# A change to a kernel

A Trainium2 kernel in raw Bass. Each change is traced through the code before it is run; then its result is given, and at the end why.

## The inputs

From the reference program:

~~~python
D_MODEL = 1024
BATCH = 1
SEQ = 256
DEPTH = 1
MEM_LEN = 256
EPS = 1e-6
CHUNK = 64
SSD_D_INNER = D_MODEL
SSD_HEAD_DIM = 64
SSD_HEADS = SSD_D_INNER // SSD_HEAD_DIM
SSD_GROUPS = 2
SSD_STATE = 128
SSD_CONV = 4
SSD_CONV_CH = SSD_D_INNER + 2 * SSD_GROUPS * SSD_STATE
DT_MIN = 1e-3
DT_MAX = 1e-1
GLA_HEADS = 4
GLA_DK = D_MODEL // 2
GLA_DV = D_MODEL
GLA_HEAD_K = GLA_DK // GLA_HEADS
GLA_HEAD_V = GLA_DV // GLA_HEADS
GLA_GATE_RANK = 16
GLA_TAU = 16.0
XATTN_HEADS = 4
XATTN_HEAD_DIM = D_MODEL // XATTN_HEADS
D_FF = -((-8 * D_MODEL) // (3 * 256)) * 256
IN_SIZES = (SSD_D_INNER, SSD_CONV_CH, SSD_HEADS,
            GLA_DK, GLA_DK, GLA_DV, GLA_DV, GLA_GATE_RANK,
            D_MODEL, D_MODEL)
IN_WIDTH = sum(IN_SIZES)
DEPTH_2 = 2
N_META = 16
N_MIXERS = 2
SB_HEADS = 16
SB_HEAD_DIM = D_MODEL // SB_HEADS
Q_BLOCK = 128
LRU_WIDTH = D_MODEL
LRU_BLOCKS = 8
LRU_BLOCK_DIM = LRU_WIDTH // LRU_BLOCKS
CONV_WIDTH = 4
LRU_C = 8.0
D_FF_2 = 4 * D_MODEL
def setup_inputs(seed=0):
    out = dict(first_inputs(seed))
    for name, value in second_inputs(seed + 1).items():
        if name != "x":
            out[name + "_2"] = value
    return out
def setup_inputs(seed=0):
    import zlib
    import numpy as np
    out = dict(_drawn_inputs(seed))
    spreads = {}
    factors = {'ssd_conv_b': 3.063,
     'ssd_norm': 4.524,
     'gla_b_a': 8.0,
     'gla_norm': 7.939,
     'norm_xattn': 8.0,
     'norm_mem': 8.0,
     'norm_ffn': 3.404,
     'norm_mix_2': 3.08,
     'lru_conv_b_2': 23.107,
     'lru_b_rg_2': 114.941,
     'lru_b_ig_2': 29.187,
     'norm_final_2': 23.511,
     'norm_mlp_2': 4.298}
    for name, (base, spread) in spreads.items():
        noise = np.random.default_rng([zlib.crc32(name.encode()), seed]).standard_normal(out[name].shape)
        drawn = base * np.exp(spread * noise) if base else spread * noise
        out[name] = __import__('jax').numpy.asarray(drawn.astype(out[name].dtype))
    for name, factor in factors.items():
        out[name] = (out[name] * factor).astype(out[name].dtype)
    return out
~~~

## The kernel

This version passes the check below. Parts that the changes do not touch are left out, as marked.

~~~python
from contextlib import ExitStack
import concourse.bass as bass
from concourse import mybir
P = 128
F32 = mybir.dt.float32
F32R = mybir.dt.float32r
BF16 = mybir.dt.bfloat16
ALU = mybir.AluOpType
ACT = mybir.ActivationFunctionType
AX = mybir.AxisListType.X
D = 1024
KB = D // P
T1 = 256
META = 16
T2 = T1 + META
EPS = 1e-6
CHUNK = 64
NCH = T1 // CHUNK
SSD_HEADS = 16
# ... lines 20 to 36 left out
OUTS = {}
_u = _e = 0
for _name, _n, _o in PHASES:
    UNITS[_name], OUTS[_name] = (_u, _n), _e
    _u += _n
# ... lines 42 to 51 stand in the diff
          ("lru", 8), ("mlp1", 8), ("fin2", 8), ("convw", 48), ("convb", 12), ("dskip", 8),
          ("ssdn", 8), ("glan", 2), ("glab", 4), ("dtb", 1), ("alog", 1), ("lconvw", 32),
          ("lconvb", 8), ("brg", 8), ("big", 8), ("lam", 8)]
PC = {}
_c = 0
for _name, _n in PARAMS:
# ... lines 58 to 71 stand in the diff
    return t[:, bass.ds(b, 1), lo:hi].rearrange("p o n -> p (o n)")
def col(t, c):
    if isinstance(c, int):
        return t[:, c:c + 1]
    return t[:, bass.ds(c, 1)]
def blocks_kernel(nc, w, wsmall, wa2, par, xT, memT, metaT, out):
    with ExitStack() as ctx:
        def sb(name, shape, dt=F32, stack=ctx):
            return stack.enter_context(nc.sbuf_tensor(name, shape, dt))
        def sem(name):
            return ctx.enter_context(nc.semaphore(name))
# ... lines 83 to 88 left out
        yh = sb("yh", [P, KB, T2], F32R)
        yl = sb("yl", [P, KB, T2], F32R)
        sq = sb("sq", [P, KB, T2])
        pr = sb("pr", [P, NPAR])
# ... lines 93 to 107 left out
        halfc = small[:, 0:60]
        expa = small[0:16, 60:61]
        dec = small[:, 64:80].rearrange("p (h c) -> p h c", h=4)
        s1 = ExitStack()
        convin = sb("convin", [P, 12, 3 + T1], stack=s1)
        xc = sb("xc", [P, 12, T1], stack=s1)
        qf = sb("qf", [P, 4, T1], stack=s1)
        kf = sb("kf", [P, 4, T1], stack=s1)
        kt = sb("kt", [P, 4, T1], stack=s1)
        bcn = sb("bcn", [P, 4, T1], stack=s1)
        etmp = sb("etmp", [P, 4, T1], stack=s1)
        khk = sb("khk", [P, 2, 512], stack=s1)
# ... lines 120 to 133 left out
        wa = bcn[:, :, :].rearrange("p a b -> p (a b)")[:, 0:512]
# ... lines 135 to 147 stand in the diff
        memsq = sb("memsq", [P, KB, T1], stack=s2)
# ... lines 149 to 175 left out
        recin = sb("recin", [P, KB, 3 + T2], stack=s5)
        uu = sb("uu", [P, KB, T2], stack=s5)
# ... lines 178 to 185 left out
        acc = ctx.enter_context(nc.psum_tensor("acc", [P, 4, 512], F32))
        mix = ctx.enter_context(nc.psum_tensor("mix", [P, 4, 512], F32))
        zbank = [mix[:, 0, :], mix[:, 1, :], mix[:, 3, :], acc[:, 0, :]]
        obank = [mix[:, 2, :], acc[:, 1, :]]
        MISCB = 3
        landed = [sem(f"landed{j}") for j in range(RING)]
        hi_ready, lo_ready, unit_done = sem("hi_ready"), sem("lo_ready"), sem("unit_done")
        evacuated = [sem(f"evacuated{j}") for j in range(4)]
        misc_ready, misc_free = sem("misc_ready"), sem("misc_free")
        head_ready, head_free = sem("head_ready"), sem("head_free")
        y_ready, y_free = sem("y_ready"), sem("y_free")
# ... lines 197 to 203 left out
        conv_step, conv_th, conv_out = sem("conv_step"), sem("conv_th"), sem("conv_out")
        dt_step, dt_act = sem("dt_step"), sem("dt_act")
        gla_step, gla_act = sem("gla_step"), sem("gla_act")
        M_ready, att_sel = sem("M_ready"), sem("att_sel")
        n_sq, n_r, n_y, o_step = sem("n_sq"), sem("n_r"), sem("n_y"), sem("o_step")
        yh_ready, yl_ready, merged = sem("yh_ready"), sem("yl_ready"), sem("merged")
# ... lines 210 to 215 left out
        lru_step, lru_act, lru_done, uh_ready, ul_ready, lru_zero, lam_step = [sem(n) for n in
# ... lines 217 to 234 left out
        def _(pool):
# ... lines 236 to 238 left out
            pool.memset(convin[:, :, 0:3], 0.0).then_inc(consts, 1)
            pool.memset(kt[:, :, :], 1.0).then_inc(consts, 1)
# ... lines 241 to 247 left out
            pool.affine_select(out=tri[:, :], in_=tri[:, :], compare_op=ALU.is_ge, fill=0.0, base=0,
# ... lines 249 to 254 stand in the diff
                pool.affine_select(out=a, in_=a, compare_op=ALU.is_ge, fill=0.0, base=0,
                                   pattern=[[0, 4], [1, P]], channel_multiplier=-1).then_inc(att_sel, 1)
                pool.wait_ge(att_sel, 2 * t + 1)
# ... lines 258 to 263 stand in the diff
            pool.memset(bmask[:, :], 0.0).then_inc(sbmask, 1)
            pool.wait_ge(sbmask, 3)
            for at, n in ((0, T2), (T2, T2 - P), (2 * T2 - P, META)):
                for tile, fill in ((nmask, 0.0), (bmask, -BIG)):
                    pool.affine_select(out=tile[:, at:at + n], in_=tile[:, at:at + n], compare_op=ALU.is_gt,
                                       fill=fill, base=0, pattern=[[1, n]], channel_multiplier=-1)\
# ... lines 270 to 275 stand in the diff
                nc.tensor.matmul(dst, whi[:, slot, n, :], rh, start=first, stop=False)
# ... lines 277 to 296 left out
            def token_pair(phase, m, ah, al, tiles):
# ... lines 298 to 300 left out
                for t, (at, n) in enumerate(tiles):
# ... lines 302 to 305 left out
                    for k in range(KB):
                        nc.tensor.matmul(dst, ah[:, k, at:at + n], whi[:, s:s + 2, k, :], start=k == 0, stop=False)
                        nc.tensor.matmul(dst, ah[:, k, at:at + n], wlo[:, s:s + 2, k, :], start=False, stop=False)
                        last = nc.tensor.matmul(dst, al[:, k, at:at + n], whi[:, s:s + 2, k, :],
# ... lines 310 to 318 stand in the diff
                    pe.wait_ge(src_ready, base + b + 1)
                    last = nc.tensor.matmul(dst[:, 0:T], mean1024[:, :], src[:, b, 0:T], start=b == 0, stop=b == KB - 1)
                for t, (at, n) in enumerate(tiles):
# ... lines 322 to 324 left out
                last.then_inc(misc_ready, 1)
# ... lines 326 to 353 left out
            def cb(grp):
# ... lines 355 to 357 left out
                nc.tensor.matmul(dst[:, 256:384], xc[:, 8 + grp, P:2 * P], xc[:, 10 + grp, P:2 * P],
                                 start=True, stop=True).then_inc(misc_ready, 1)
            def x_by_token(n):
                t, hf = divmod(n, 2)
                dst = misc_bank(f"xt{n}")
                for i in range(4):
                    last = nc.tensor.transpose(dst[:, P * i:P * i + P], xc[:, 4 * hf + i, P * t:P * t + P], ident[:, :])
                last.then_inc(misc_ready, 1)
# ... lines 366 to 371 stand in the diff
                nc.tensor.matmul(dst[:, 0:P], identb[:, :], bigm[:, :], start=False, stop=False)
                nc.tensor.matmul(dst[:, 256:384], identb[:, :], bigm[:, :], start=False, stop=True)\
                    .then_inc(head_ready, 1)
# ... lines 375 to 380 stand in the diff
                    nc.tensor.matmul(mix[po:po + 64, 2, 0:256], xk_[:, 0, 64 * h:64 * h + 64], L[:, buf, 0:256],
                                     start=True, stop=False)
                    last = nc.tensor.matmul(mix[po:po + 64, 2, P:256], xk_[:, 1, 64 * h:64 * h + 64],
                                            L[:, buf, 256:384], start=False, stop=True)
                last.then_inc(y_ready, 1)
            def kh_by_token(t):
                dst = misc_bank(f"kht{t}")
                pe.wait_ge(gla_step, 6)
# ... lines 389 to 391 left out
            def gla_scores(t):
# ... lines 393 to 396 left out
                last.then_inc(misc_ready, 1)
            def chunk_update(n):
                c, hp = divmod(n, 2)
                po = CHUNK * (c % 2)
                dst = misc_bank(f"u{n}")
                for i in range(2):
                    h = 2 * hp + i
                    last = nc.tensor.matmul(dst[:, 256 * i:256 * i + 256], khk[po:po + CHUNK, c // 2, P * h:P * h + P],
                                            vt[po:po + CHUNK, c // 2, 256 * h:256 * h + 256], start=True, stop=True)
# ... lines 406 to 411 stand in the diff
                    vc = 256 * h + P * vb
                    for t in range(2):
                        nc.tensor.matmul(dst[:, at + P * t:at + P * t + P], vt[:, t, vc:vc + P], att[:, t, h, :],
# ... lines 415 to 421 stand in the diff
            pe.wait_ge(consts, 16)
            stream_stats("mix", T1, tiles1)
# ... lines 424 to 426 left out
            for phase, count in (("xbc", 12), ("q", 4), ("k", 4), ("v", 8), ("z", 8), ("r", 8), ("gs", 8), ("gg", 8)):
                for n in range(count):
# ... lines 429 to 432 left out
                        unit(phase, n, n % 4, xh, xl, T1)
# ... lines 434 to 446 stand in the diff
                            decay_row(2 * j)
# ... lines 448 to 450 left out
                    if m in (30, 32):
# ... lines 452 to 458 stand in the diff
                                pe.wait_ge(n_sq, 4 * grp + b + 1)
# ... lines 460 to 472 stand in the diff
                                b = 4 * i + 2 * hd + vb
                                pe.wait_ge(n_sq, 8 + 2 * i + hd + 1)
                                last = nc.tensor.matmul(dst[:, 256 * hd:256 * hd + 256], mean256[:, :], sq[:, b, 0:T1],
                                                        start=vb == 0, stop=vb == 1)
                        last.then_inc(misc_ready, 1)
# ... lines 478 to 634 left out
        def _(act):
# ... lines 636 to 644 left out
            def operand(norm, b, T):
                act.activation(blk(xh, b, 0, T), blk(hT, b, T2 - T, T2), ACT.Copy,
                               scale=col(pr, b + PC[norm])).then_inc(xh_ready, 1)
                square(b, T)
            def rms(name, T, tiles=(), norms_before=0):
                act.wait_ge(misc_ready, R["st_" + name] + 1)
                if norms_before:
                    act.wait_ge(rstd_ready, norms_before)
                src = mix[:, MISCB, :]
                ins = act.activation(rt[:, 0:T], src[:, 0:T], ACT.Sqrt, bias=EPS)
# ... lines 655 to 660 stand in the diff
                    for j in range(4):
                        split_hi(u0 + j + 4, 4 * i)
                        if body is not None:
                            body(i, j)
            act.dma_start(hT[:, :, META:T2], xT).then_inc(x_in, 16)
            act.dma_start(pr[:, :], par).then_inc(par_in, 16)
# ... lines 667 to 685 left out
            fl = lambda x: x[:, :, :].rearrange("p a b -> p (a b)")
            m = silus = 0
            for phase, count in (("xbc", 12), ("q", 4), ("k", 4), ("v", 8), ("z", 8), ("r", 8), ("gs", 8), ("gg", 8)):
                for n in range(count):
                    split_hi(m + 4)
                    dst = dict(z=sz, r=sr, gs=sg1, gg=sg2).get(phase)
                    if dst is not None:
                        act.wait_ge(evacuated[n % 4], (OUTS[phase] + n) // 4 + 1)
                        if phase == "gg":
# ... lines 695 to 716 stand in the diff
                        j = (m - 27) // 2
                        for h in (2 * j, 2 * j + 1):
                            act.wait_ge(head_ready, h + 1)
                            if h == 0:
                                act.wait_ge(misc_free, R["ctok"] + 1)
# ... lines 722 to 726 left out
                            act.activation(L[:, h % 3, 256:384], src[:, 256:384], ACT.Exp, scale=-1.0,
                                           bias=ctok[:, 1, h:h + 1]).then_inc(head_free, 1)
                    if m in (31, 33):
                        t = (m - 31) // 2
                        act.wait_ge(misc_ready, R[f"kht{t}"] + 1)
                        act.activation(khk[:, t, :], mix[:, MISCB, :], ACT.Copy).then_inc(misc_free, 1)
                    if m in (35, 37):
                        t = (m - 35) // 2
# ... lines 735 to 765 stand in the diff
                            .then_inc(misc_free, 1)
                    m += 1
            act.wait_ge(yl_ready, 8)
# ... lines 769 to 795 left out
            for p in range(XH):
                act.wait_ge(sm_step, 4 * p + 2)
                for t in range(2):
                    ins = act.activation(prob[:, p % 2, t, :], mix[:, p % 2, 256 * t:256 * t + 256], ACT.Exp,
# ... lines 800 to 811 left out
            def after_residual(phase, norm, T):
                def body(i, j):
                    act.wait_ge(evacuated[j], i + (OUTS[phase] // 4 + 1))
                    operand(norm, 4 * i + j, T)
# ... lines 816 to 827 left out
            for n in range(22):
                split_hi(u0 + n + 4)
                if (FFN_KB * m + FFN_KB - 1) // 8 == n:
                    act.wait_ge(evacuated[m % 4], (OUTS["ffo"] + m) // 4 + 1)
# ... lines 832 to 839 left out
# ... lines 840 to 847 stand in the diff
            def pair_out(p):
                act.wait_ge(pv_done, 2 * p + 2)
                act.activation(yh[:, p, :], obank[p % 2][:, 0:T2], ACT.Copy).then_inc(yh_ready, 1)
# ... lines 851 to 865 left out
            def mlp_up(n):
                def body(i, j):
                    act.wait_ge(evacuated[j], i + (OUTS[f"up{n}"] // 4 + 1))
                    act.activation(t4[:, j, :], t4[:, j, :], ACT.Square).then_inc(hid_ready, 1)
                    act.wait_ge(hid_ready, 4 * i + (2 * FFN_KB + MLP_KB * n + j + 1))
                    act.activation(blk(hh, 4 * i + j, 0, T2), t4[:, j, :], ACT.Copy).then_inc(hh_ready, 1)
# ... lines 872 to 926 left out
        def _(dve):
# ... lines 928 to 938 left out
            def units_loop(phase, body, after=None):
                u0, n = UNITS[phase]
                with dve.Fori(0, n // 4) as i:
                    for j in range(4):
                        dve.wait_ge(unit_done, 4 * i + (u0 + j + 1))
                        body(i, j)
                        split_lo(u0 + j + 4, 4 * i)
                        if after is not None:
                            after(i, j)
# ... lines 948 to 959 left out
                def body(i, j):
                    h = blk(hT, 4 * i + j, T2 - T, T2)
                    dve.tensor_tensor(h, acc[:, j, 0:T], h, ALU.add).then_inc(evacuated[j], 1)
# ... lines 963 to 966 left out
                def body(i, j):
                    d = blk(dst, 4 * i + j, 0, T)
                    r = (rstd if by is None else by)[:, 0:T]
                    if times is None:
                        ins = dve.tensor_tensor(d, acc[:, j, 0:T], r, ALU.mult)
                    else:
                        ins = dve.scalar_tensor_tensor(out=d, in0=acc[:, j, 0:T], scalar=times, in1=r,
                                                       op0=ALU.mult, op1=ALU.mult)
                    ins.then_inc(evacuated[j], 1)
# ... lines 976 to 1002 left out
            for phase, count in (("xbc", 12), ("q", 4), ("k", 4), ("v", 8), ("z", 8), ("r", 8), ("gs", 8), ("gg", 8)):
                for n in range(count):
# ... lines 1005 to 1035 left out
                    if m == 3:
                        dve.wait_ge(dt_act, 4)
                        dve.scalar_tensor_tensor(out=dtT[0:16, :], in0=xdt[0:16, :], scalar=0.0, in1=lnb[0:16, :],
                                                 op0=ALU.max, op1=ALU.add).then_inc(dt_step, 1)
# ... lines 1040 to 1042 left out
                        dve.tensor_tensor_scan(csn[:, 0:T1], one16[0:16, :], adt[0:16, :], 0.0, ALU.mult, ALU.add)\
# ... lines 1044 to 1085 stand in the diff
                    if m == 20:
                        dve.wait_ge(gla_act, 7)
# ... lines 1088 to 1116 stand in the diff
                            dve.scalar_tensor_tensor(out=y[:, b, :], in0=xc[:, b, :], scalar=g("dskip", b),
                                                     in1=mix[:, 2, 0:T1], op0=ALU.mult, op1=ALU.add)\
                                .then_inc(y_free, 1)
# ... lines 1120 to 1155 stand in the diff
                dve.wait_ge(misc_free, R[f"st_gla{i}"] + 1)
                r = ro[:, 2 * i:2 * i + 2, :].rearrange("p a b -> p (a b)")
# ... lines 1158 to 1163 stand in the diff
                dve.wait_ge(o_step, m + 1)
# ... lines 1165 to 1167 left out
                dve.scalar_tensor_tensor(out=sg1[:, m, :], in0=sg1[:, m, :], scalar=1.0, in1=acc[:, m % 4, 0:T1],
                                         op0=ALU.add, op1=ALU.mult).then_inc(evacuated[m % 4], 1)
                dve.wait_ge(yh_ready, 8 + m + 1)
                dve.tensor_tensor(xl[:, m, 0:T1], o[:, m, :], xh[:, m, 0:T1].bitcast(F32), ALU.subtract)\
                    .then_inc(yl_ready, 1)
# ... lines 1173 to 1187 left out
            body, after = residual("wo", "xattn", T1)
# ... lines 1189 to 1303 left out
                def body(i, j):
                    dve.scalar_tensor_tensor(out=t4[:, j, :], in0=acc[:, j, 0:T2], scalar=0.0, in1=rstd[:, :],
                                             op0=ALU.max, op1=ALU.mult).then_inc(evacuated[j], 1)
# ... lines 1307 to 1329 left out
            dve.wait_ge(lru_zero, 1)
# ... lines 1331 to 1334 left out
            dve.tensor_tensor(soft, negc, soft, ALU.add).then_inc(lam_step, 1)
            dve.wait_ge(lam_step, 5)
            dve.tensor_scalar(negc, soft, -4.0, None, ALU.mult).then_inc(lam_step, 1)
# ... lines 1338 to 1361 stand in the diff
            for j in range(4):
                dve.wait_ge(evacuated[j], OUTS["gate"] // 4)
            dve.wait_ge(lam_step, 8)
            for b in range(KB):
                ins = dve.tensor_scalar(aa[:, b, :], thr[:, b, :], 1.0, negc[:, b:b + 1], ALU.add, ALU.mult)
            ins.then_inc(lru_step, 1)
# ... lines 1368 to 1474 left out
    ins = {n: nc.dram_tensor(n, a.shape, mybir.dt.from_np(a.dtype), kind="ExternalInput").ap()
           for n, a in arrays.items()}
# ... lines 1477 to 1480 left out
~~~

## The check

Each version is built for the chip and then run in the instruction-level simulator with its race detector on. The run must end, and the outputs must be finite and agree with the reference within bounds. A version can fail by a data race, a semaphore race, a deadlock, NaN or inf, wrong values, a read of memory that it has not written, or a refusal by the build. The simulator fills memory that was never written with NaN and refuses most reads of bytes that still belong to an earlier tile.

## Change 1, to the kernel above

~~~diff
--- before.py
+++ after.py
@@ -42,10 +42,19 @@
     _e += _o
 NU = _u
 MISC = ["st_mix", "small", "gate0", "gate1", "ctok", "cb0", "cb1", "xt0", "xt1", "xt2", "xt3",
-        "kht0", "kht1", "att0", "att1", "st_ssd", "u0", "u1", "u2", "u3", "u4", "u5", "o0", "o1", "o2", "o3",
+        "kht0", "kht1", "att0", "att1", "u0", "u1", "u2", "u3", "u4", "u5", "o0", "o1", "o2", "o3", "st_ssd",
         "st_gla0", "st_gla1", "st_mem", "st_xattn", "pt0", "pt1", "pt2", "pt3",
         "st_ffn", "st_fin1", "st_sb", "st_mlp0", "st_lru", "st_mlp1", "st_fin2"]
 R = {name: n for n, name in enumerate(MISC)}
+GROUPS = [(("gate0", "gate1"), (3, 0)),
+          (("cb0", "cb1", "xt0", "xt1", "xt2", "xt3"), (3, 0, 1, 2, 3, 2)),
+          (("o0", "o1", "o2", "o3"), (3, 0, 1, 2))]
+BANK = {name: 3 for name in MISC}
+FREE = dict(R)
+for _names, _banks in GROUPS:
+    for _i, _name in enumerate(_names):
+        BANK[_name] = _banks[_i]
+        FREE[_name] = max([R[_names[0]]] + [R[_names[_j]] + 1 for _j in range(_i) if _banks[_j] == _banks[_i]])
 OPER = {name: n for n, name in enumerate(["mix", "xattn", "ffn", "sb", "mlp0", "lru", "mlp1"])}
 STAT = {name: n for n, name in enumerate(["mix", "xattn", "ffn", "fin1", "sb", "mlp0", "lru", "mlp1", "fin2"])}
 PARAMS = [("mix", 8), ("mem", 8), ("xattn", 8), ("ffn", 8), ("fin1", 8), ("sb", 8), ("mlp0", 8),
@@ -58,14 +67,6 @@
     PC[_name] = _c
     _c += _n
 NPAR = _c
-def quads(eng, count, body):
-    if count == 4:
-        for j in range(4):
-            body(j, j)
-    else:
-        with eng.Fori(0, count // 4) as i:
-            for j in range(4):
-                body(4 * i + j, j)
 def blk(t, b, lo, hi):
     if isinstance(b, int):
         return t[:, b, lo:hi]
@@ -135,13 +136,13 @@
         cflat = convin[:, :, :].rearrange("p a b -> p (a b)")
         y = cflat[:, 0:2048].rearrange("p (b t) -> p b t", b=KB)
         att = cflat[:, 2048:3072].rearrange("p (t h l) -> p t h l", t=2, h=4)
-        state = xc[:, :, :].rearrange("p a b -> p (a b)").rearrange("p (c h v) -> p c h v", c=3, h=4)
+        state = (kf, bcn, etmp)
         o = flat.rearrange("p (b t) -> p b t", b=KB)
         sflat = sq[:, :, :].rearrange("p a b -> p (a b)")
         CB = sflat[:, 0:768].rearrange("p (g l) -> p g l", g=2)
         L = sflat[:, 768:1920].rearrange("p (n l) -> p n l", n=3)
-        ry = bcn[:, 0:2, :]
-        ro = etmp
+        ry = kt[:, 0:2, :]
+        ro = khk[:, :, :].rearrange("p a b -> p (a b)").rearrange("p (h t) -> p h t", h=4)
         s1.close()
         s2 = ExitStack()
         mem = sb("mem", [P, KB, T1], stack=s2)
@@ -249,6 +250,25 @@
                                pattern=[[-1, P]], channel_multiplier=1).then_inc(consts, 1)
             pool.affine_select(out=bigm[:, :], in_=bigm[:, :], compare_op=ALU.is_ge, fill=BIG, base=0,
                                pattern=[[1, P]], channel_multiplier=-1).then_inc(consts, 1)
+            for c in range(12):
+                x = convin[:, c, :]
+                if c == 0:
+                    pool.wait_ge(conv_step, 1)
+                pool.wait_ge(evacuated[c % 4], c // 4 + 1)
+                pool.tensor_scalar(xc[:, c, :], x[:, 3:3 + T1], halfc[:, 36 + c:37 + c], halfc[:, 48 + c:49 + c],
+                                   ALU.mult, ALU.add).then_inc(conv_step, 1)
+                for tap in (2, 1, 0):
+                    pool.wait_ge(conv_step, 4 * c + 4 - tap)
+                    pool.scalar_tensor_tensor(out=xc[:, c, :], in0=x[:, tap:tap + T1],
+                                              scalar=halfc[:, 12 * tap + c:12 * tap + c + 1], in1=xc[:, c, :],
+                                              op0=ALU.mult, op1=ALU.add).then_inc(conv_step, 1)
+            def masked_decay(h):
+                if h == 0:
+                    pool.wait_ge(misc_free, R["cb1"] + 1)
+                pool.wait_ge(head_free, h + 1)
+                pool.tensor_tensor(L[:, h % 3, :], L[:, h % 3, :], CB[:, h // 8, :], ALU.mult).then_inc(M_ready, 1)
+            for h in range(10):
+                masked_decay(h)
             for t in range(2):
                 pool.wait_ge(misc_free, R[f"att{t}"] + 1)
                 a = att[:, t, :, :]
@@ -258,6 +278,12 @@
                 pool.affine_select(out=a[:, :, CHUNK:P], in_=a[:, :, CHUNK:P], compare_op=ALU.is_ge, fill=0.0,
                                    base=-CHUNK, pattern=[[0, 4], [0, CHUNK]], channel_multiplier=1)\
                     .then_inc(att_sel, 1)
+                for h in ((10, 11), (12, 13, 14, 15))[t]:
+                    masked_decay(h)
+            for b in range(KB):
+                pool.wait_ge(yh_ready, b + 1)
+                pool.tensor_tensor(yl[:, b, 0:T1], y[:, b, :], yh[:, b, 0:T1].bitcast(F32), ALU.subtract)\
+                    .then_inc(yl_ready, 1)
             pool.wait_ge(unit_done, UNITS["sq"][0])
             pool.memset(skT[:, :, T2:KPAD], 0.0).then_inc(sbmask, 1)
             pool.memset(nmask[:, :], -1.0).then_inc(sbmask, 1)
@@ -270,6 +296,19 @@
                         .then_inc(sbmask, 1)
             pool.wait_ge(unit_done, UNITS["rec"][0])
             pool.memset(recin[:, :, 0:3], 0.0).then_inc(lru_zero, 1)
+            pool.wait_ge(lru_zero, 1)
+            with pool.Fori(0, 2) as i:
+                for j in range(4):
+                    b = 4 * i + j
+                    u_ = blk(uu, b, 0, T2)
+                    pool.wait_ge(evacuated[j], i + (OUTS["rec"] // 4 + 1))
+                    pool.tensor_scalar(u_, blk(recin, b, 3, 3 + T2), col(pr, b + (PC["lconvw"] + 24)),
+                                       col(pr, b + PC["lconvb"]), ALU.mult, ALU.add).then_inc(lru_step, 1)
+                    for tap in (2, 1, 0):
+                        pool.wait_ge(lru_step, 16 * i + (4 * j + 3 - tap))
+                        pool.scalar_tensor_tensor(out=u_, in0=blk(recin, b, tap, tap + T2),
+                                                  scalar=col(pr, b + (PC["lconvw"] + 8 * tap)), in1=u_,
+                                                  op0=ALU.mult, op1=ALU.add).then_inc(lru_step, 1)
         @block.tensor
         def _(pe):
             def products(dst, slot, n, rh, rl, first, last):
@@ -310,9 +349,9 @@
                                                 start=False, stop=k == KB - 1)
                 last.then_inc(unit_done, 2)
             def misc_bank(name):
-                if R[name]:
-                    pe.wait_ge(misc_free, R[name])
-                return mix[:, MISCB, :]
+                if FREE[name]:
+                    pe.wait_ge(misc_free, FREE[name])
+                return mix[:, BANK[name], :]
             def mean_squares(name, src, src_ready, base, T, tiles=()):
                 dst = misc_bank(name)
                 for b in range(KB):
@@ -366,6 +405,8 @@
             def decay_row(h):
                 if h >= 2:
                     pe.wait_ge(head_free, h - 1)
+                else:
+                    pe.wait_ge(misc_free, R["xt0"] + 1)
                 dst = mix[:, h % 2, :]
                 sel = ident[0:16, h:h + 1].broadcast_to([16, P])
                 nc.tensor.matmul(dst[:, 0:384], sel, csn[:, :], start=True, stop=False)
@@ -375,6 +416,8 @@
             def ssd_out(j):
                 if j:
                     pe.wait_ge(y_free, j)
+                else:
+                    pe.wait_ge(misc_free, R["xt3"] + 1)
                 pe.wait_ge(M_ready, 2 * j + 2)
                 for h in (2 * j, 2 * j + 1):
                     po, buf = 64 * (h % 2), h % 3
@@ -406,6 +449,8 @@
                 last.then_inc(misc_ready, 1)
             def gla_out(h):
                 dst = misc_bank(f"o{h}")
+                if h:
+                    pe.wait_ge(*((head_free, SSD_HEADS) if h < 3 else (y_free, 8)))
                 pe.wait_ge(att_sel, 4)
                 for vb in range(2):
                     at = 256 * vb
@@ -415,7 +460,7 @@
                                          start=vb == 0 and t == 0, stop=False)
                     for c in range(1, NCH):
                         last = nc.tensor.matmul(dst[:, at + CHUNK * c:at + CHUNK * c + CHUNK],
-                                                state[:, c - 1, h, P * vb:P * vb + P],
+                                                state[c - 1][:, h, P * vb:P * vb + P],
                                                 qf[:, h, CHUNK * c:CHUNK * c + CHUNK],
                                                 start=False, stop=vb == 1 and c == NCH - 1)
                 last.then_inc(misc_ready, 1)
@@ -434,13 +479,16 @@
                     if m == 3:
                         gla_gates(0)
                         gla_gates(1)
-                    if m == 7:
+                    if m == 5:
                         dt_by_token()
                     if m == 25:
                         cb(0)
                         cb(1)
-                        for i in range(4):
-                            x_by_token(i)
+                        x_by_token(0)
+                        x_by_token(1)
+                    if m == 27:
+                        x_by_token(2)
+                        x_by_token(3)
                     if m >= 27 and m % 2 and m <= 43:
                         j = (m - 27) // 2
                         if j < 8:
@@ -452,7 +500,11 @@
                         kh_by_token((m - 30) // 2)
                     if m in (34, 36):
                         gla_scores((m - 34) // 2)
-                    if m == 46:
+                    if 38 <= m < 44:
+                        chunk_update(m - 38)
+                    if 44 <= m < 48:
+                        gla_out(m - 44)
+                    if m == 48:
                         dst = misc_bank("st_ssd")
                         for grp in range(2):
                             for b in range(4):
@@ -460,13 +512,8 @@
                                 last = nc.tensor.matmul(dst[:, 256 * grp:256 * grp + 256], mean512[:, :],
                                                         sq[:, 4 * grp + b, 0:T1], start=b == 0, stop=b == 3)
                         last.then_inc(misc_ready, 1)
-                    if m in (47, 48, 49):
-                        chunk_update(2 * (m - 47))
-                        chunk_update(2 * (m - 47) + 1)
-                    if m in (51, 52, 53, 54):
-                        gla_out(m - 51)
-                    if m in (56, 57):
-                        i = m - 56
+                    if m in (53, 54):
+                        i = m - 53
                         dst = misc_bank(f"st_gla{i}")
                         for hd in range(2):
                             for vb in range(2):
@@ -655,6 +702,9 @@
                 for t, n in enumerate(tiles):
                     ins = act.activation(rtt[0:n, t:t + 1], src[0:n, 300 + t:301 + t], ACT.Sqrt, bias=EPS)
                 ins.then_inc(misc_free, 1)
+            def exp_ln_tables():
+                act.add_instruction(mybir.InstLoadActFuncSet(act_func_set_id=6, name=nc.get_next_instruction_name(),
+                                                             engine=mybir.EngineType.Activation))
             def units_loop(phase, body=None):
                 u0, n = UNITS[phase]
                 with act.Fori(0, n // 4) as i:
@@ -695,22 +745,25 @@
                             act.wait_ge(n_y, 8)
                         act.activation(dst[:, n, :], t4[:, n % 4, 0:T1], ACT.Tanh).then_inc(th_ready, 1)
                     if m == 1:
+                        exp_ln_tables()
                         act.wait_ge(dt_step, 1)
                         softplus_of(xdt[0:16, :], lnb[0:16, :], dt_act, 0)
                         act.activation(expa, pr[0:16, PC["alog"]:PC["alog"] + 1], ACT.Exp).then_inc(dt_act, 1)
-                    if m % 2 and m < 24:
-                        c = m // 2
+                    if 12 <= m < 24:
+                        c = m - 12
                         act.wait_ge(conv_step, 4 * c + 5)
                         if c >= 4:
                             act.wait_ge(conv_out, c - 3)
                         act.activation(sg1[:, c % 4, :], xc[:, c, :], ACT.Tanh).then_inc(conv_th, 1)
-                    if m == 5:
+                    if m == 6:
                         act.wait_ge(misc_free, R["gate1"] + 1)
                         softplus_of(fl(khk), fl(etmp), gla_act, 0)
                     if m == 10:
+                        act.wait_ge(gla_step, 2)
+                        act.activation(fl(kt), fl(bcn), ACT.Exp, scale=1.0 / 16).then_inc(gla_act, 1)
+                    if m == 11:
                         act.wait_ge(gla_step, 3)
                         act.activation(fl(etmp), fl(etmp), ACT.Exp, scale=1.0 / 16).then_inc(gla_act, 1)
-                        act.activation(fl(kt), fl(bcn), ACT.Exp, scale=1.0 / 16).then_inc(gla_act, 1)
                         act.activation(fl(khk), fl(bcn), ACT.Exp, scale=-1.0 / 16).then_inc(gla_act, 1)
                         act.activation(dec, last_b, ACT.Exp, scale=-1.0 / 16).then_inc(gla_act, 1)
                     if m >= 27 and m % 2 and m <= 41:
@@ -735,31 +788,33 @@
                         act.wait_ge(misc_ready, R[f"att{t}"] + 1)
                         act.activation(att[:, t, :, :].rearrange("p h l -> p (h l)"), mix[:, MISCB, :], ACT.Copy)\
                             .then_inc(misc_free, 1)
-                    if m == 45:
+                    if m == 46:
                         for b in range(KB):
                             act.wait_ge(n_y, b + 1)
                             if b == 0:
                                 act.wait_ge(y_ready, 8)
                             act.activation(sq[:, b, 0:T1], y[:, b, :], ACT.Square).then_inc(n_sq, 1)
-                    if m == 47:
+                    if m == 49:
                         act.wait_ge(misc_ready, R["st_ssd"] + 1)
                         act.activation(ry.rearrange("p a b -> p (a b)"), mix[:, MISCB, :], ACT.Sqrt, bias=EPS)\
                             .then_inc(misc_free, 1)
-                    if 48 <= m < 56:
-                        b = m - 48
+                    if 51 <= m < 59:
+                        b = m - 51
                         act.wait_ge(n_y, 9 + b)
                         act.activation(yh[:, b, 0:T1], y[:, b, :], ACT.Copy).then_inc(yh_ready, 1)
-                    if 52 <= m < 56:
-                        h = m - 52
+                    if 45 <= m < 49:
+                        h = m - 45
                         act.wait_ge(misc_ready, R[f"o{h}"] + 1)
-                        act.activation(sq[:, 2 * h:2 * h + 2, 0:T1],
-                                       mix[:, MISCB, :].rearrange("p (a b) -> p a b", a=2), ACT.Square)\
-                            .then_inc(n_sq, 1)
                         act.activation(o[:, 2 * h:2 * h + 2, :],
-                                       mix[:, MISCB, :].rearrange("p (a b) -> p a b", a=2), ACT.Copy)\
+                                       mix[:, BANK[f"o{h}"], :].rearrange("p (a b) -> p a b", a=2), ACT.Copy)\
                             .then_inc(misc_free, 1)
-                    if m in (57, 58):
-                        i = m - 57
+                    if m in (50, 51):
+                        for h in (2 * (m - 50), 2 * (m - 50) + 1):
+                            act.wait_ge(misc_free, R[f"o{h}"] + 1)
+                            act.activation(sq[:, 2 * h:2 * h + 2, 0:T1], o[:, 2 * h:2 * h + 2, :], ACT.Square)\
+                                .then_inc(n_sq, 1)
+                    if m in (54, 55):
+                        i = m - 54
                         act.wait_ge(misc_ready, R[f"st_gla{i}"] + 1)
                         act.activation(ro[:, 2 * i:2 * i + 2, :],
                                        mix[:, MISCB, :].rearrange("p (a b) -> p a b", a=2), ACT.Sqrt, bias=EPS)\
@@ -840,8 +895,7 @@
             units_loop("sq")
             units_loop("sk")
             HB = SSD_HEADS + XH
-            act.add_instruction(mybir.InstLoadActFuncSet(act_func_set_id=6, name=nc.get_next_instruction_name(),
-                                                         engine=mybir.EngineType.Activation))
+            exp_ln_tables()
             def log_keep(h):
                 act.wait_ge(head_ready, HB + h + 1)
                 softplus_of(zbank[h % 4][:, 0:ZC], sp[:, h % 4, :], sb_act, 3 * h)
@@ -1044,42 +1098,30 @@
                             .then_inc(dt_step, 1)
                         dve.wait_ge(dt_step, 4)
                         dve.tensor_copy(csn[:, T1:384], csn[:, P:T1]).then_inc(dt_step, 1)
-                    if m == 3:
+                    if m == 4:
                         for i in range(4):
                             dve.wait_ge(misc_ready, R[f"gate{i // 2}"] + 1)
-                            ins = dve.tensor_scalar(gx[:, i, :], misc[:, 256 * (i % 2):256 * (i % 2) + 256],
+                            ins = dve.tensor_scalar(gx[:, i, :], mix[:, BANK[f"gate{i // 2}"], 256 * (i % 2):256 * (i % 2) + 256],
                                                     g("glab", i), -1.0, ALU.add, ALU.mult)
                             if i % 2:
                                 ins.then_inc(misc_free, 1)
-                    if m == 7:
+                    if m == 8:
                         dve.wait_ge(gla_act, 3)
                         dve.scalar_tensor_tensor(out=fl(khk), in0=fl(khk), scalar=0.0, in1=fl(etmp),
                                                  op0=ALU.max, op1=ALU.add).then_inc(gla_step, 1)
                         dve.wait_ge(gla_step, 1)
                         dve.tensor_tensor_scan(fl(bcn), fl(kt), fl(khk), 0.0, ALU.mult, ALU.add).then_inc(gla_step, 1)
+                    if m == 9:
                         dve.wait_ge(gla_step, 2)
                         bc = bcn[:, :, :].rearrange("p h (c s) -> p (h c) s", s=CHUNK)
                         dve.tensor_tensor(etmp[:, :, :].rearrange("p h (c s) -> p (h c) s", s=CHUNK), bc,
                                           bc[:, :, CHUNK - 1:CHUNK].broadcast_to([P, 16, CHUNK]), ALU.subtract)\
                             .then_inc(gla_step, 1)
-                    if m == 8:
+                    if m == 6:
                         dve.wait_ge(misc_ready, R["ctok"] + 1)
                         dve.tensor_copy(ctok[:, :, :].rearrange("p a b -> p (a b)"), misc[:, 0:64]).then_inc(misc_free, 1)
-                    if m % 2 and m < 24:
-                        c = m // 2
-                        x = convin[:, c, :]
-                        if c == 0:
-                            dve.wait_ge(conv_step, 1)
-                        dve.wait_ge(evacuated[c % 4], c // 4 + 1)
-                        dve.tensor_scalar(xc[:, c, :], x[:, 3:3 + T1], halfc[:, 36 + c:37 + c], halfc[:, 48 + c:49 + c],
-                                          ALU.mult, ALU.add).then_inc(conv_step, 1)
-                        for tap in (2, 1, 0):
-                            dve.wait_ge(conv_step, 4 * c + 4 - tap)
-                            dve.scalar_tensor_tensor(out=xc[:, c, :], in0=x[:, tap:tap + T1],
-                                                     scalar=halfc[:, 12 * tap + c:12 * tap + c + 1], in1=xc[:, c, :],
-                                                     op0=ALU.mult, op1=ALU.add).then_inc(conv_step, 1)
-                    if m % 2 == 0 and 2 <= m <= 24:
-                        c = m // 2 - 1
+                    if 13 <= m < 25:
+                        c = m - 13
                         dve.wait_ge(conv_th, c + 1)
                         dve.scalar_tensor_tensor(out=xc[:, c, :], in0=sg1[:, c % 4, :], scalar=1.0, in1=xc[:, c, :],
                                                  op0=ALU.add, op1=ALU.mult).then_inc(conv_out, 1)
@@ -1088,29 +1130,25 @@
                         for i in range(4):
                             dve.wait_ge(evacuated[i], OUTS["v"] // 4)
                         dve.tensor_tensor(fl(etmp), fl(kf), fl(etmp), ALU.mult).then_inc(gla_step, 1)
+                    if m == 21:
                         dve.tensor_tensor(fl(kt), fl(kf), fl(kt), ALU.mult).then_inc(gla_step, 1)
+                    if m == 22:
                         dve.scalar_tensor_tensor(out=fl(qf), in0=fl(qf), scalar=float(P) ** -0.5, in1=fl(khk),
                                                  op0=ALU.mult, op1=ALU.mult).then_inc(gla_step, 1)
                     if m == 25:
                         for grp in range(2):
                             dve.wait_ge(misc_ready, R[f"cb{grp}"] + 1)
-                            dve.tensor_copy(CB[:, grp, :], misc[:, 0:384]).then_inc(misc_free, 1)
-                        for i in range(4):
+                            dve.tensor_copy(CB[:, grp, :], mix[:, BANK[f"cb{grp}"], 0:384]).then_inc(misc_free, 1)
+                    if m in (25, 27):
+                        for i in (m - 25, m - 24):
                             t, hf = divmod(i, 2)
                             dve.wait_ge(misc_ready, R[f"xt{i}"] + 1)
                             dve.tensor_tensor(xk_[:, t, 512 * hf:512 * hf + 512].rearrange("p (h c) -> p h c", c=64),
-                                              misc.rearrange("p (h c) -> p h c", c=64),
+                                              mix[:, BANK[f"xt{i}"], :].rearrange("p (h c) -> p h c", c=64),
                                               ctok[:, 2 + t, 8 * hf:8 * hf + 8].rearrange("p (h o) -> p h o", o=1)
                                               .broadcast_to([P, 8, 64]), ALU.mult).then_inc(misc_free, 1)
                     if m >= 27 and m % 2 and m <= 43:
                         j = (m - 27) // 2
-                        if j < 8:
-                            for h in (2 * j, 2 * j + 1):
-                                if h == 0:
-                                    dve.wait_ge(misc_free, R["xt0"])
-                                dve.wait_ge(head_free, h + 1)
-                                dve.tensor_tensor(L[:, h % 3, :], L[:, h % 3, :], CB[:, h // 8, :], ALU.mult)\
-                                    .then_inc(M_ready, 1)
                         if j:
                             b = j - 1
                             dve.wait_ge(y_ready, b + 1)
@@ -1120,36 +1158,29 @@
                             dve.wait_ge(y_free, b + 1)
                             dve.wait_ge(silu_done, b + 1)
                             dve.tensor_tensor(y[:, b, :], y[:, b, :], sz[:, b, :], ALU.mult).then_inc(n_y, 1)
-                    if m == 48:
+                    if m == 50:
                         dve.wait_ge(misc_free, R["st_ssd"] + 1)
                         ryf = ry.rearrange("p a b -> p (a b)")
                         dve.reciprocal(ryf, ryf).then_inc(n_r, 1)
                         dve.wait_ge(n_r, 1)
-                    if 48 <= m < 56:
-                        b = m - 48
+                    if 50 <= m < 58:
+                        b = m - 50
                         dve.wait_ge(n_sq, 8)
                         dve.scalar_tensor_tensor(out=y[:, b, :], in0=y[:, b, :], scalar=g("ssdn", b),
                                                  in1=ry[:, b // 4, :], op0=ALU.mult, op1=ALU.mult).then_inc(n_y, 1)
-                    if 49 <= m < 57:
-                        b = m - 49
-                        dve.wait_ge(yh_ready, b + 1)
-                        dve.tensor_tensor(yl[:, b, 0:T1], y[:, b, :], yh[:, b, 0:T1].bitcast(F32), ALU.subtract)\
-                            .then_inc(yl_ready, 1)
-                    if m in (47, 48, 49):
-                        c = m - 47
-                        for hp in range(2):
-                            dve.wait_ge(misc_ready, R[f"u{2 * c + hp}"] + 1)
-                            for i in range(2):
-                                h = 2 * hp + i
-                                u = misc[:, 256 * i:256 * i + 256]
-                                if c == 0:
-                                    ins = dve.tensor_copy(state[:, 0, h, :], u)
-                                else:
-                                    dve.wait_ge(misc_free, R[f"u{2 * (c - 1) + hp}"] + 1)
-                                    ins = dve.scalar_tensor_tensor(out=state[:, c, h, :], in0=state[:, c - 1, h, :],
-                                                                   scalar=dec[:, h, c:c + 1], in1=u,
-                                                                   op0=ALU.mult, op1=ALU.add)
-                            ins.then_inc(misc_free, 1)
+                    if 39 <= m < 45:
+                        c, hp = divmod(m - 39, 2)
+                        dve.wait_ge(misc_ready, R[f"u{m - 39}"] + 1)
+                        for h in (2 * hp, 2 * hp + 1):
+                            u = misc[:, 256 * (h % 2):256 * (h % 2) + 256]
+                            if c == 0:
+                                ins = dve.tensor_copy(state[0][:, h, :], u)
+                            else:
+                                dve.wait_ge(misc_free, R[f"u{2 * (c - 1) + hp}"] + 1)
+                                ins = dve.scalar_tensor_tensor(out=state[c][:, h, :], in0=state[c - 1][:, h, :],
+                                                               scalar=dec[:, h, c:c + 1], in1=u,
+                                                               op0=ALU.mult, op1=ALU.add)
+                        ins.then_inc(misc_free, 1)
                     m += 1
             u0 = UNITS["ups"][0]
             for i in range(2):
@@ -1158,6 +1189,7 @@
                 dve.reciprocal(r, r).then_inc(n_r, 1)
             dve.wait_ge(n_r, 3)
             dve.wait_ge(th_ready, 32)
+            dve.wait_ge(yl_ready, 8)
             for m in range(8):
                 dve.scalar_tensor_tensor(out=o[:, m, :], in0=o[:, m, :], scalar=g("glan", m % 2), in1=ro[:, m // 2, :],
                                          op0=ALU.mult, op1=ALU.mult).then_inc(o_step, 1)
@@ -1338,24 +1370,16 @@
             for n in range(2):
                 dve.tensor_scalar(half[:, 8 * n:8 * n + 8], pr[:, PC["brg"] + 8 * n:PC["brg"] + 8 * n + 8], 0.5, None,
                                   ALU.mult).then_inc(lam_step, 1)
-            def rec_conv(i, j):
+            def rec_lo(i, j):
                 b = 4 * i + j
                 u_ = blk(uu, b, 0, T2)
-                dve.wait_ge(evacuated[j], i + (OUTS["rec"] // 4 + 1))
-                dve.tensor_scalar(u_, blk(recin, b, 3, 3 + T2), col(pr, b + (PC["lconvw"] + 24)),
-                                  col(pr, b + PC["lconvb"]), ALU.mult, ALU.add).then_inc(lru_step, 1)
-                for tap in (2, 1, 0):
-                    dve.wait_ge(lru_step, 16 * i + (4 * j + 3 - tap))
-                    dve.scalar_tensor_tensor(out=u_, in0=blk(recin, b, tap, tap + T2),
-                                             scalar=col(pr, b + (PC["lconvw"] + 8 * tap)), in1=u_,
-                                             op0=ALU.mult, op1=ALU.add).then_inc(lru_step, 1)
                 dve.wait_ge(uh_ready, 4 * i + (j + 1))
                 dve.tensor_tensor(blk(ul, b, 0, T2), u_, blk(uh, b, 0, T2).bitcast(F32), ALU.subtract)\
                     .then_inc(ul_ready, 1)
             def rec(i, j):
                 dve.tensor_tensor(blk(recin, 4 * i + j, 3, 3 + T2), acc[:, j, 0:T2], rstd[:, :], ALU.mult)\
                     .then_inc(evacuated[j], 1)
-            units_loop("rec", rec, rec_conv)
+            units_loop("rec", rec, rec_lo)
             for gate in range(2):
                 dve.wait_ge(unit_done, UNITS["rgig"][0] + gate + 1)
                 split_lo(UNITS["rgig"][0] + gate + 4)
~~~

### Trace

1. Hunks in order.
- `MISC` moves `st_ssd` after `o3`. `GROUPS`, `BANK` and `FREE` spread gates, cb/xt and o over mix banks 0-3. `quads` is removed.
- `state` becomes `(kf, bcn, etmp)`, `ry` goes to `kt`, `ro` to `khk`.
- Pool gains the SSD conv, the 16 L*CB products, the `yl` subtraction and the LRU conv.
- PE: `misc_bank` uses the tables. `decay_row`, `ssd_out` and `gla_out` gain waits. ctok, xt2/3, chunk updates, o, st_ssd and st_gla change their m.
- ACT: an explicit table load, and moved conv tanh, gate exps, squares and copies.
- DVE: conv, products, `yl` and LRU conv are removed, the rest re-timed, and `yl_ready` 8 is waited.

2. Numbering. st_mix 0, small 1, gates 2-3, ctok 4, cb 5-6, xt 7-10, kht 11-12, att 13-14, u 15-20, o 21-24, st_ssd 25, st_gla 26-27. `FREE`: both gates 2; cb0, cb1, xt0, xt1 all 5; xt2 = max(5, 6) = 6; xt3 = max(5, 9) = 9; all o are 21. xt2 reuses bank 3 after cb0 is freed (6), and xt3 reuses bank 2 after xt1 is freed (9). DVE frees cb0 to xt3 in index order, so the counts name the right tenants.

3. Can the spread tenants meet heads or y in a bank? `decay_row(0)` and `decay_row(1)` wait `R["xt0"] + 1` = 8, so cb1 (bank 0) and xt0 (bank 1) have been read. `ssd_out(0)` waits 11, covering xt1 and xt3 in bank 2. It also covers the `xk_` writes, which the removed DVE product used to imply through `M_ready`. o1 and o2 wait `head_free` 16 and o3 waits `y_free` 8; each is the last reader of its bank. st_ssd waits 25, so all four o copies are out.

4. Pool conv. One earlier `conv_step` increment exists. At c=0, `tensor_scalar` makes 2 and the taps wait 2, 3, 4. At c=1 it makes 6 and tap 2 waits 6. c=11 ends at 49, equal to ACT's `4 * c + 5`. `evacuated[c % 4]` orders the body of `convin`. Its three zero columns come from Pool's own memset, which raises `consts`; any Pool wait on that count and the lines that produce the first `conv_step` are left out.

5. Does that conv lose a reader's protection? ACT's tanh at m=12+c waits the final tap; DVE at m=13+c waits `conv_th` c+1. The `sg1` slot for c=4 waits `conv_out` 1, made at DVE m=13 while ACT is at 16. At c=11, ACT (m=23) needs 8, made at DVE m=20, which needs `conv_th` 8 from ACT m=19. Nothing circular. `y` and `att` overwrite `convin` only after ACT has seen `conv_step` 49, and DVE inherits that through `conv_th`.

6. Could Pool's fixed order deadlock? It does products 0-9, att0 (misc_free 14), 10-11, att1 (15), 12-15. PE at m=37 needs M_ready 10, before att0 matters. At m=39 it needs 12; att0 was scored at PE m=34 and copied at ACT m=35, after heads 8 and 9. At m=41 it needs 14; att1 is PE 36, ACT 37. ACT head 13 reuses head 10's slot, so it needs pair 5, whose products follow att0 only. This chain ends without a cycle.

7. CB and L. Product 0 waits misc_free 7, both CB copies done, and `head_free` h+1 for ACT's L write. ACT squares into `sq` at m=46 after `y_ready` 8, which PE reaches through M_ready 16, so Pool's reads are over.

8. Gates. DVE frees both at m=4 and ACT starts softplus at 6, giving gla_act 3. DVE m=8 makes gla_step 1 and 2. ACT m=10 overwrites `kt` after the scan (2). DVE m=9 makes 3 and ACT m=11 waits it. gla_act still ends at 7, and DVE m=20 waits 7. gla_step 4, 5, 6 fall at m=20, 21, 22; PE's kht waits 6. ctok at PE m=5 waits misc_free 4 from DVE m=4, which needs only unit 4.

9. Storage of `state`. `kf` is last read by DVE at m=21 and written at 39. `bcn` is written at 41, after gla_act 7. `etmp`, read by PE for kht, is written at 43 after u4 is ready. Chunk updates at PE 38-43 wait 15 onward, which includes both `khk` copies. DVE handles u5 at m=44 and o0 waits 21, so every state block is complete. Shape [P,4,256] indexed `[:, h, P*vb:...]` matches.

10. `ry` overwrites `kt` at ACT m=49 after st_ssd is ready, with PE's scores earlier in its in-order matmul stream. `ro` overwrites `khk` (2*512 = 4*256) at 54, after every chunk update. The definition of `flat` under `o` is left out, and so is the memory load that recycles stack s1; those cannot be settled here.

11. Tail. o copies run at ACT 45-48, and PE st_ssd at 48 waits 25. DVE m=50 waits 26 from ACT 49. ACT m=51 waits n_y 9 from DVE 50. Squares of o at ACT 50-51 come after st_ssd's reads of `sq`, and n_sq 9+h matches PE's `8 + 2*i + hd + 1`. st_gla1 at PE m=54 waits 27 from ACT 54, which needs n_y 12 from DVE 53. All resolve.

12. `yl` on Pool waits `yh_ready` b+1. DVE later increments `yl_ready` too; could the counts mix? The new `dve.wait_ge(yl_ready, 8)` separates them.

13. LRU conv. Waits `16*i + 4*j + 3 - tap` match: i=0,j=0 gives 1, 2, 3; i=1,j=3 gives 29, 30, 31; the end is 32. The memset is closed by `lru_zero` 1. Storage reuse under `uu` is ordered by DVE's rec evacuations. DVE's later `lru_step` increment follows uh_ready 8; ACT's wait behind that is left out.

14. Legality. New Pool operands are all SBUF; no PSUM is touched. The Trainium skill ("GPSIMD Engine Reference") describes two-input elementwise work there as slow but available; it does not settle `scalar_tensor_tensor` on Pool specifically. The table load repeats an existing instruction, and later Tanh needs another set, loaded by the back end according to "ScalarE: Activation LUTs". A hidden caller of `quads` is not visible.

15. Weighing. No printed line yields a fault. The riskiest new access is PE reading `xk_` and reusing bank 2 in `ssd_out(0)`, closed by `pe.wait_ge(misc_free, R["xt3"] + 1)`. Remaining doubt lies in Pool's three-operand instruction and the hidden alias of `o`. The forecast is a pass.

Verdict before the run: it passes the check (chance of passing: 77 in 100).

### Result

The version was refused by the build.

~~~text
ValueError: I-147: Engine Pool is invalid for TensorScalarPtr instruction. Must be DVE. A scalar_tensor_tensor runs only on the Vector engine (DVE), and the compiler refuses the program. Use nc.vector.scalar_tensor_tensor
  line 1502, in kernel: blocks_kernel(nc, out=out, **ins)
  line 235, in blocks_kernel: @block.gpsimd
  line 262, in _: pool.scalar_tensor_tensor(out=xc[:, c, :], in0=x[:, tap:tap + T1],
~~~

## Trying a fix

Step 14 left open whether `scalar_tensor_tensor` may run on Pool, and that is the fault: I-147 refuses it at line 262, the SSD tap that change 1 moved to Pool. The LRU tap in `pool.Fori(0, 2)` has the same slip. Each tap needs a Pool multiply into a temporary and an add, ordered by a separate semaphore so `conv_step` and `lru_step` keep their counts.

~~~diff
--- before.py
+++ after.py
@@ -204,4 +204,5 @@
         th_ready, silu_done = sem("th_ready"), sem("silu_done")
         conv_step, conv_th, conv_out = sem("conv_step"), sem("conv_th"), sem("conv_out")
+        tap_mul = sem("tap_mul")
         dt_step, dt_act = sem("dt_step"), sem("dt_act")
         gla_step, gla_act = sem("gla_step"), sem("gla_act")
@@ -260,7 +261,9 @@
                 for tap in (2, 1, 0):
                     pool.wait_ge(conv_step, 4 * c + 4 - tap)
-                    pool.scalar_tensor_tensor(out=xc[:, c, :], in0=x[:, tap:tap + T1],
-                                              scalar=halfc[:, 12 * tap + c:12 * tap + c + 1], in1=xc[:, c, :],
-                                              op0=ALU.mult, op1=ALU.add).then_inc(conv_step, 1)
+                    tmp = sflat[:, 1920:1920 + T1]
+                    pool.tensor_scalar(tmp, x[:, tap:tap + T1], halfc[:, 12 * tap + c:12 * tap + c + 1], None,
+                                       ALU.mult).then_inc(tap_mul, 1)
+                    pool.wait_ge(tap_mul, 3 * c + 3 - tap)
+                    pool.tensor_tensor(xc[:, c, :], tmp, xc[:, c, :], ALU.add).then_inc(conv_step, 1)
             def masked_decay(h):
                 if h == 0:
@@ -307,7 +310,9 @@
                     for tap in (2, 1, 0):
                         pool.wait_ge(lru_step, 16 * i + (4 * j + 3 - tap))
-                        pool.scalar_tensor_tensor(out=u_, in0=blk(recin, b, tap, tap + T2),
-                                                  scalar=col(pr, b + (PC["lconvw"] + 8 * tap)), in1=u_,
-                                                  op0=ALU.mult, op1=ALU.add).then_inc(lru_step, 1)
+                        pool.tensor_scalar(sq[:, 0, :], blk(recin, b, tap, tap + T2),
+                                           col(pr, b + (PC["lconvw"] + 8 * tap)), None,
+                                           ALU.mult).then_inc(tap_mul, 1)
+                        pool.wait_ge(tap_mul, 12 * i + (36 + 3 * j + 3 - tap))
+                        pool.tensor_tensor(u_, sq[:, 0, :], u_, ALU.add).then_inc(lru_step, 1)
         @block.tensor
         def _(pe):
~~~

Both Pool forms now stand beside accepted or plausible ones: `tensor_scalar` with pointer scalars came before line 262 without complaint. SSD products use the 256 columns of `sq` past `L`; LRU products use `sq[:, 0, :]`. `tap_mul` reaches 36, then 60, while the old counts stay. Earlier reads of `sq` for statistics likely precede the awaited evacuations. Hidden aliases of `sq`, the semaphore total and faults that the build had not reached remain risks. Chance of passing: 66 in 100.

The patched version passed the check.

The pass confirms that Pool takes a `tensor_scalar` multiply and a `tensor_tensor` add here, and that the new waits and the scratch in `sq` bring no race; it was not run on a chip. The patch cures the fault and keeps both convolutions on Pool. It gives up the fused tap: counted as executed, 60 more Pool compute instructions and 60 more waits, with one more semaphore. That nothing left out holds live data in those bytes of `sq` was a guess, which the run bears out. No run tested the LRU hunk alone.

## Why change 1 failed

The deciding rule comes from the build's message: a `scalar_tensor_tensor` belongs to the Vector engine alone, wherever its operands lie. No semaphore value, bank or byte enters into it. Before the change these lines were safe because `dve` issued the taps of both convolutions.

The LRU call would be refused by the same rule, but the build never got that far. The `pool.tensor_tensor` calls for `L` and `yl` stay in the patched version, which passed, so the refusal is about this instruction and not about elementwise work on Pool.

On a chip. The build refuses this version, so no program exists and nothing reaches a chip.

The trace in hindsight. Step 14 went wrong. It had the right question, "it does not settle `scalar_tensor_tensor` on Pool specifically", yet the forecast was a pass at 77. Having every operand in SBUF settles only that Pool can reach the memory, not that it has the instruction. The page it leaned on discusses two-input elementwise work, and here `in0`, a per-partition `scalar` and `in1` meet in one call with two operations. Step 15 repeats the error: "No printed line yields a fault" is false, since the printed `pool.scalar_tensor_tensor` is the refused line, and the riskiest change was that instruction and not the reading of `xk_`.

The printed code offered a warning. In the passing kernel, every printed `scalar_tensor_tensor` is issued by `dve`, while the printed Pool work is `memset` and `affine_select`. That pattern could not prove a ban, but it made this the deciding risk. Steps 4 and 13 counted the semaphores of those loops correctly, for instance 49 and 32, and the patched version keeps those counts. They did not ask whether the instructions could be built.

To carry over. When a change moves work from the Vector engine to Pool, check each instruction by name for that engine, not only where its operands lie. A `scalar_tensor_tensor` must stay on DVE or be split: the `tensor_scalar` and `tensor_tensor` calls of the patched version were accepted on Pool, and the split there uses a temporary and a wait between the two; no run tested it without that wait.
